# A change to a kernel

A Trainium2 kernel in Tile for eight cores. Each change is traced through the code before it is run; then its result is given, and at the end why.

## The inputs

From the reference program:

~~~python
D_MODEL = 1024
BATCH = 1
SEQ = 256
DEPTH = 2
GRID_W = 64
CTX_LEN = 256
N_MIXERS = 3
N_MOD = 6
EPS = 1e-6
S5_GROUP = 16
S5_GROUPS = D_MODEL // S5_GROUP
S5_STATE = 64
N_DIRS = 2
DT_MIN = 1e-3
DT_MAX = 1e-1
POOL_WINDOWS = (2, 4, 8, 16)
POOL_GROUPS = len(POOL_WINDOWS)
POOL_WIDTH = D_MODEL // POOL_GROUPS
FNET_GROUPS = 4
FNET_WIDTH = D_MODEL // FNET_GROUPS
D_FF = 2816
N_EXPERTS = 8
TOP_K = 2
D_FF_EXPERT = 3584
N_S5_LAYERS = (DEPTH - 1) // N_MIXERS + 1
N_POOL_LAYERS = (DEPTH - 2) // N_MIXERS + 1
N_FNET_LAYERS = (DEPTH - 3) // N_MIXERS + 1
N_DENSE_LAYERS = (DEPTH + 1) // 2
N_MOE_LAYERS = DEPTH // 2
kernel_name = "hybrid_s5_pool_fourier_moe_dit"
~~~

The reference program's inputs, by name, type and shape, before any split over the cores:

~~~text
x: bfloat16 [1, 256, 1024]
c: bfloat16 [1, 1024]
ctx: bfloat16 [1, 256, 1024]
c_ctx: bfloat16 [1024]
ada_w: bfloat16 [2, 1024, 6144]
ada_b: bfloat16 [2, 6144]
norm_mix: bfloat16 [2, 1024]
norm_ffn: bfloat16 [2, 1024]
norm_final: bfloat16 [1024]
s5_lambda_re: bfloat16 [1, 2, 64, 64]
s5_lambda_im: bfloat16 [1, 2, 64, 64]
s5_log_step: bfloat16 [1, 2, 64]
s5_b_re: bfloat16 [1, 2, 64, 64, 16]
s5_b_im: bfloat16 [1, 2, 64, 64, 16]
s5_c_re: bfloat16 [1, 2, 64, 16, 64]
s5_c_im: bfloat16 [1, 2, 64, 16, 64]
s5_d: bfloat16 [1, 1024]
s5_glu_w: bfloat16 [1, 1024, 1024]
s5_glu_b: bfloat16 [1, 1024]
pool_w: bfloat16 [1, 4, 256, 256]
pool_b: bfloat16 [1, 1024]
pool_scale: bfloat16 [1, 1024]
fnet_w: bfloat16 [0, 1024, 1024]
fnet_b: bfloat16 [0, 1024]
ffn_w_gate: bfloat16 [1, 1024, 2816]
ffn_w_up: bfloat16 [1, 1024, 2816]
ffn_w_down: bfloat16 [1, 2816, 1024]
moe_router: bfloat16 [1, 1024, 8]
moe_w_gate: bfloat16 [1, 8, 1024, 3584]
moe_w_up: bfloat16 [1, 8, 1024, 3584]
moe_w_down: bfloat16 [1, 8, 3584, 1024]
~~~

## The kernel

This version passes the check below. Parts that the changes do not touch are left out, as marked.

~~~python
import contextlib
import numpy as np
import ml_dtypes
import concourse.bass as bass
from concourse import mybir
DBG = None
BF = mybir.dt.bfloat16
F32 = mybir.dt.float32
ALU = mybir.AluOpType
ACTF = mybir.ActivationFunctionType
S3 = ("core_a", "core_b", "hbm")
EPS = 1e-6
def input_shard_spec():
    g = (None, None, S3)
    return {
        "s5_lambda_re": g + (None,),
        "s5_lambda_im": g + (None,),
        "s5_log_step": g,
        "s5_b_re": g + (None, None),
        "s5_b_im": g + (None, None),
        "s5_c_re": g + (None, None),
        "s5_c_im": g + (None, None),
        "s5_d": (None, S3),
        "s5_glu_w": (None, None, S3),
        "s5_glu_b": (None, S3),
        "ffn_w_gate": (None, None, S3),
        "ffn_w_up": (None, None, S3),
        "ffn_w_down": (None, S3, None),
        "moe_w_gate": (None, ("core_a", "core_b"), None, "hbm"),
        "moe_w_up": (None, ("core_a", "core_b"), None, "hbm"),
        "moe_w_down": (None, ("core_a", "core_b"), "hbm", None),
    }
def _consts():
    kk = np.tile(np.concatenate([7.0 - np.arange(8), [1.0, 8.0, 0.5], 8.0 * np.arange(64)]), (128, 1))
    kk[64:, 0:8] = np.arange(8)
    f32 = np.ascontiguousarray(kk.astype(np.float32))
    iota = np.tile(np.arange(256), (128, 1))
# ... lines 38 to 65 left out
def kernel(tc, ins, outs):
    nc = tc.nc
    V, A, PL, T, SP = nc.vector, nc.scalar, nc.gpsimd, nc.tensor, nc.sync
    out = outs[0]
    dep = mybir.DependencyInfo(mybir.DependencyClass.Sync, mybir.DependencyReason.DATA)
    def after(i, m):
        tc.add_manual_dep(i.ins, m.ins.name, dep, reason="pace")
        return i
    def dump(name, ap):
        if DBG is None:
            return
        t = nc.dram_tensor("dbg_" + name, list(ap.shape), ap.dtype, kind="Internal")
        DBG[name] = "dbg_" + name
        SP.dma_start(out=t[:] if len(ap.shape) == 1 else t[:], in_=ap)
    pid_sp = SP.partition_id()
    pid_v = V.partition_id()
    pid_p = PL.partition_id()
    cb_np, cs_np = _consts()
    cb_d = nc.inline_tensor(cb_np, name="cst_bf16")
    m4_d = nc.inline_tensor(np.ascontiguousarray(np.tile(np.eye(32), (4, 4)).astype(np.float32)), name="cst_m4")
    cs_d = nc.inline_tensor(cs_np, name="cst_shift")
    with (
        tc.sbuf_pool(name="P", bufs=1) as P,
        tc.sbuf_pool(name="RB", bufs=1) as RBP,
        tc.sbuf_pool(name="C", bufs=1) as C,
        tc.sbuf_pool(name="R", bufs=1) as R,
        tc.psum_pool(name="PSA", bufs=4) as PSA,
        tc.psum_pool(name="PSB", bufs=2) as PSB,
    ):
        def psa(shape=(128, 512), dt=F32):
            return PSA.tile(list(shape), dt, name="pa", tag="pa")
        def psb(shape=(128, 1024), dt=F32):
            return PSB.tile(list(shape), dt, name="pb", tag="pb")
        cur = {"A": 57344, "B": 114688, "G": 43008, "W": 28672}
        def ralloc(reg, shape, dt, name):
            n = int(np.prod(shape[1:])) * (4 if dt == F32 else 2)
            t = R.tile(list(shape), dt, name=name, tag=name, offset=cur[reg])
            cur[reg] += (n + 31) // 32 * 32
            lim = {"A": 114688, "B": 172032, "G": 57344, "W": 43008}[reg]
            assert cur[reg] <= lim, (name, cur[reg])
            return t
        def ct(shape, dt, name, off):
            return C.tile(list(shape), dt, name=name, tag=name, offset=off)
        def pt(shape, dt, name):
            return P.tile(list(shape), dt, name=name, tag=name)
        RB0 = RBP.tile([128, 2048], BF, name="RB0")
        RB1 = RBP.tile([128, 2048], BF, name="RB1")
        adag = RBP.tile([128, 8, 18], F32, name="adag")
        cball = pt([128, 1432], BF, "cb")
        kk = cball[:, 0:150].bitcast(F32)
        cb = cball[:, 152:1432]
        iota = cb[:, 1024:1280]
        ident = cb[:, 0:128]
        sel = cb[:, 128:256].rearrange("p (s c) -> p s c", s=2)
        poolm = cb[:, 256:768].rearrange("p (w c) -> p w c", w=4)
        tri = cb[:, 768:896]
        ones = cb[:, 896:1024]
        es = contextlib.ExitStack()
        cc = es.enter_context(tc.collective(replica_groups=[list(range(8))], shared_outs=[RB0[:], RB1[:], adag[:]], sems=13))
        def ag(dst, src, i, pat, rearr=False):
            kw = {"rearrange": pat} if rearr else {"repeat": pat}
            inc = cc.remote_dma_broadcast_einops(dst, src, remote_sem=cc.sems[i], **kw)
            return cc.wait_inc(cc.sems[i], inc, acquire=[dst])
        ccol = pt([128, 2, 8], BF, "ccol")
        lam = ralloc("G", [8, 2, 128], BF, "lam")
        lst = pt([8, 2], BF, "lst")
        dcolb = pt([128, 1], BF, "dcolb")
        Bsb = ralloc("G", [128, 2, 8, 16], BF, "Bsb")
        Csb = ralloc("G", [128, 2, 128], BF, "Csb")
        epsc = pt([128, 1], F32, "epsc")
        V.memset(epsc[:], EPS)
        mhalf = pt([128, 1], F32, "mhalf")
        V.memset(mhalf[:], -0.5)
        dum2 = pt([128, 1], F32, "dum2")
        zz = pt([128, 128], BF, "zz")
        V.memset(zz[:], 0.0)
        SP.dma_start(out=lst[:], in_=ins["s5_log_step"][0].rearrange("d g -> g d"))
        SP.dma_start(out=lam[:, 0, :].rearrange("g (d p) -> g d p", d=2), in_=ins["s5_lambda_re"][0].rearrange("d g p -> g d p"))
        SP.dma_start(out=lam[:, 1, :].rearrange("g (d p) -> g d p", d=2), in_=ins["s5_lambda_im"][0].rearrange("d g p -> g d p"))
        A.dma_start(out=cball[:, 0:280], in_=cb_d[:, 0:280])
        A.activation(dum2[:], mhalf[:], ACTF.Exp)
        SP.dma_start(out=ccol[:, 0, :], in_=ins["c_ctx"][:].rearrange("(p k) -> p k", k=8))
        SP.dma_start(out=ccol[:, 1, :], in_=ins["c"][0].rearrange("(p k) -> p k", k=8))
        X = ralloc("B", [128, 4, 1024], BF, "X")
        for d in range(2):
            for i, n in enumerate(("s5_b_re", "s5_b_im")):
                SP.dma_start(out=Bsb[64 * d : 64 * d + 64, i], in_=ins[n][0, d].rearrange("g p h -> p g h"))
        SP.dma_start(out=X[64:128], in_=ins["x"][0].rearrange("(p s) n -> p s n", s=4))
        for i, n in enumerate(("s5_c_re", "s5_c_im")):
            SP.dma_start(out=Csb[:, i, :].rearrange("q (d p) -> q d p", d=2), in_=ins[n][0].rearrange("d g h p -> (g h) d p"))
        wm = ralloc("A", [128, 8, 2, 128], BF, "wm")
        awv = [ins["ada_w"][l].rearrange("(p k) n -> p k n", k=8) for l in range(2)]
        SP.dma_start(out=wm[:, :, 0, :], in_=awv[0][:, :, bass.ds(pid_sp * 128, 128)])
        rowt = pt([1, 3, 128], BF, "rowt")
        SP.dma_start(out=rowt[:, 0, :], in_=ins["ada_b"][0:1, bass.ds(pid_sp * 128, 128)])
        SP.dma_start(out=rowt[:, 1, :], in_=ins["ada_b"][0:1, bass.ds(pid_sp * 128 + 1024, 128)])
        SP.dma_start(out=rowt[:, 2, :], in_=ins["norm_mix"][0:1, bass.ds(pid_sp * 128, 128)])
        SP.dma_start(out=wm[:, :, 1, :], in_=awv[0][:, :, bass.ds(pid_sp * 128 + 1024, 128)])
        SP.dma_start(out=cb[:, 128:1024], in_=cb_d[:, 280:1176])
        csh = ralloc("B", [128, 480], BF, "csh")
        SP.dma_start(out=dcolb[:], in_=ins["s5_d"][0].rearrange("(p o) -> p o", o=1))
        AN = (4, 5)
        awb = [ralloc("A", [128, 8, 128 * AN[l]], BF, "awb%d" % l) for l in range(2)]
        cur["A"] += 6144
        vr = ralloc("G", [50, 128], BF, "vr")
        def lawb(l, h):
            SP.dma_start(out=awb[l][:, 4 * h : 4 * h + 4], in_=awv[l][:, 4 * h : 4 * h + 4, bass.ds(pid_sp * (128 * AN[l]) + (6144 - 1024 * AN[l]), 128 * AN[l])])
        def lvb(l):
            SP.dma_start(out=vr[41 + 4 * l : 45 + 5 * l], in_=ins["ada_b"][l, bass.ds(pid_sp * (128 * AN[l]) + (6144 - 1024 * AN[l]), 128 * AN[l])].rearrange("(t p) -> t p", p=128))
        lawb(0, 0)
        lvb(0)
        lvb(1)
        SP.dma_start(out=vr[0:8], in_=ins["norm_mix"][1].rearrange("(k p) -> k p", p=128))
        lawb(0, 1)
        SP.dma_start(out=vr[8:24], in_=ins["norm_ffn"][:].rearrange("l (k p) -> (l k) p", p=128))
        SP.dma_start(out=vr[24:32], in_=ins["pool_b"][0].rearrange("(k p) -> k p", p=128))
        SP.dma_start(out=vr[32:40], in_=ins["pool_scale"][0].rearrange("(k p) -> k p", p=128))
        SP.dma_start(out=vr[40:41], in_=ins["s5_glu_b"][:])
# ... lines 184 to 186 left out
        SP.dma_start(out=gluw[:], in_=ins["s5_glu_w"][0].rearrange("(k p) n -> p k n", p=128))
# ... lines 188 to 190 left out
        SP.dma_start(out=wfg[:], in_=ins["ffn_w_gate"][0].rearrange("(k p) n -> p k n", p=128))
        SP.dma_start(out=wfu[:], in_=ins["ffn_w_up"][0].rearrange("(k p) n -> p k n", p=128))
        poolw = pt([128, 8, 256], BF, "poolw")
        SP.dma_start(out=wfd[:, 0:2], in_=ins["ffn_w_down"][0, 0:256].rearrange("(k p) n -> p k n", p=128))
        SP.dma_start(out=wfd[0:96, 2], in_=ins["ffn_w_down"][0, 256:352])
# ... lines 196 to 200 left out
        def load_gu(i, up, qs, m=None):
            wl, src, base, nm = (wu, usrc, 57344, "wu%d") if up else (wg, gsrc, 0, "wg%d")
            if wl[i] is None:
                wl[i] = R.tile([128, 8, 896], BF, name=nm % i, tag=nm % i, offset=base + 14336 * i)
            t = wl[i]
            for a_, b_ in qs:
                d_ = SP.dma_start(out=t[:, a_:b_], in_=src[i // 2][:, a_:b_, 896 * (i % 2) : 896 * (i % 2) + 896])
                if m is not None:
                    after(d_, m)
        FULL = ((0, 4), (4, 8))
        def load_d(p):
            t = R.tile([128, 28, 256], BF, name="wd%d" % p, tag="wd%d" % p, offset=114688 + 14336 * p)
            for a_, b_ in ((0, 14), (14, 28)) if p < 3 else ((0, 14), (14, 21), (21, 28)):
                SP.dma_start(out=t[:, a_:b_], in_=dsrc[a_ // 14][:, a_ % 14 : a_ % 14 + b_ - a_, 256 * p : 256 * p + 256])
            wd[p] = t
        def rsq(dst, src, n, shape, E_=PL):
            E_.tensor_scalar(dst, src, 1.0 / n, EPS, ALU.mult, ALU.add)
            PL.tensor_tensor(dst, dst, mhalf[:].to_broadcast(shape), ALU.pow)
        def warm(n, al=psa):
            wt_ = al()
            for _ in range(n):
                T.matmul(wt_[:, 0:512], ident, cb[:, 0:512], start=True, stop=True)
        ms = contextlib.ExitStack()
        ms.enter_context(tc.manual_schedule(engines={mybir.EngineType.PE, mybir.EngineType.Activation, mybir.EngineType.DVE, mybir.EngineType.SP, mybir.EngineType.Pool}))
        zi_ = ralloc("G", [128, 384], BF, "zi_")
        osel = pt([128, 2, 32], BF, "osel")
        PL.memset(zi_[:], 0.0)
        PL.dma_start(out=X[0:64], in_=ins["ctx"][0].rearrange("(p s) n -> p s n", s=4))
        PL.tensor_copy(zi_[:, 128:256], ident)
        PL.tensor_copy(osel[:, 0], zi_[:, bass.ds(pid_p * 32 + 128, 32)])
        PL.tensor_copy(osel[:, 1], zi_[:, bass.ds(pid_p * 32, 32)])
        lstb = ralloc("G", [8, 128], BF, "lstb")
        V.tensor_copy(lstb[:].rearrange("g (d p) -> g d p", d=2), lst[:].unsqueeze(2).to_broadcast([8, 2, 64]))
        pl_ = psa((128, 24), BF)
        for i, s in enumerate((lam[:, 0, :], lam[:, 1, :], lstb[:])):
            T.transpose(pl_[:, 8 * i : 8 * i + 8], s, ident[0:8, 0:8])
        lt = pt([128, 24], F32, "lt")
        V.tensor_copy(lt[:], pl_[:])
        lre, lim = lt[:, 0:8], lt[:, 8:16]
        sm = ralloc("G", [128, 16, 8], F32, "sm")
        _n = [0]
        def small():
            _n[0] += 1
            return sm[:, _n[0] - 1, :]
        step = small()
        A.activation(step, lt[:, 16:24], ACTF.Exp)
        a_, yb = small(), small()
        V.tensor_tensor(a_, lre, step, ALU.mult)
        V.scalar_tensor_tensor(yb, lim, 1.0 / (2 * np.pi), step, ALU.mult, ALU.mult)
        E = ralloc("G", [128, 8, 10], F32, "E")
        V.tensor_tensor(E[:], a_.unsqueeze(2).to_broadcast([128, 8, 10]), kk[:, 0:10].unsqueeze(1).to_broadcast([128, 8, 10]), ALU.mult)
        A.activation(E[:], E[:], ACTF.Exp)
        th = small()
        A.activation(th, a_, ACTF.Tanh, scale=0.5)
        sct = pt([128, 2, 8], F32, "sct")
        A.activation(sct[:], ccol[:], ACTF.Tanh, scale=0.5)
        MG = 12582912.0
        TPI = 6.283185
        ph = ralloc("A", [128, 2, 8, 64], F32, "ph")
        pr = ralloc("A", [128, 2, 8, 64], F32, "pr")
        phs = ralloc("G", [128, 2, 8, 11], F32, "phs")
        prs = ralloc("G", [128, 2, 8, 11], F32, "prs")
        def phase(E_, ph_, pr_, k0, k1):
            n = k1 - k0
            E_.tensor_tensor(ph_[:, 0], yb.unsqueeze(2).to_broadcast([128, 8, n]), kk[:, k0:k1].unsqueeze(1).to_broadcast([128, 8, n]), ALU.mult)
            E_.tensor_scalar(ph_[:, 1], ph_[:, 0], 0.25, None, ALU.add)
            E_.tensor_scalar(pr_[:], ph_[:], MG, -MG, ALU.add, ALU.add)
            E_.tensor_tensor(ph_[:], ph_[:], pr_[:], ALU.subtract)
        phase(V, phs, prs, 0, 11)
        V.memset(csh[:], 0.0)
        V.tensor_copy(csh[:, 112:240], ident)
        with nc.allow_low_precision("sums of at most one nonzero term"):
            V.tensor_reduce(csh[:, 464:480], ident.rearrange("p (a b) -> p b a", b=16), mybir.AxisListType.X, ALU.add)
        sc2 = pt([128, 2, 8], F32, "sc2")
        V.scalar_tensor_tensor(sc2[:], sct[:], 1.0, ccol[:], ALU.add, ALU.mult)
        sch = pt([128, 2, 8], BF, "sch")
        V.tensor_scalar(sch[:], sc2[:], 0.5, None, ALU.mult)
        scb = sch[:, 1]
        em1, t0 = small(), small()
        V.tensor_scalar(t0, th, -1.0, 1.0, ALU.mult, ALU.add)
        V.reciprocal(t0, t0)
        V.scalar_tensor_tensor(em1, th, 2.0, t0, ALU.mult, ALU.mult)
        nr, t1, t2, t3, t4, l2, kr, ki = [small() for _ in range(8)]
        V.tensor_tensor(l2, lre, lre, ALU.mult)
        V.tensor_tensor(t3, lim, lim, ALU.mult)
        V.tensor_tensor(l2, l2, t3, ALU.add)
        V.reciprocal(l2, l2)
        tr = ralloc("G", [128, 2, 8, 11], F32, "tr")
        A.activation(tr[:].rearrange("p a g k -> p (a g k)"), phs[:].rearrange("p a g k -> p (a g k)"), ACTF.Sin, scale=TPI)
        PW = ralloc("G", [128, 2, 8, 9], F32, "PW")
        V.tensor_tensor(PW[:, 0], E[:, :, 0:9], tr[:, 1, :, 0:9], ALU.mult)
        V.tensor_tensor(PW[:, 1], E[:, :, 0:9], tr[:, 0, :, 0:9], ALU.mult)
        Px = ralloc("A", [128, 2, 8, 8, 16], BF, "Px")
        for i in range(2):
            A.activation(Px[:, i], PW[:, i, :, 0:8].unsqueeze(3).to_broadcast([128, 8, 8, 16]), ACTF.Copy)
        Ct = ralloc("G", [128, 3, 8, 16], BF, "Ct")
        pc = psa((128, 256), BF)
# ... lines 298 to 305 left out
        V.tensor_tensor(t1, nr, lre, ALU.mult)
        V.tensor_tensor(t4, nr, lim, ALU.mult)
        V.tensor_tensor(t1, t1, t2, ALU.add)
        V.tensor_tensor(t3, t3, t4, ALU.subtract)
        V.tensor_tensor(kr, t1, l2, ALU.mult)
        V.tensor_tensor(ki, t3, l2, ALU.mult)
        Bb = ralloc("G", [128, 2, 8, 16], BF, "Bb")
        bt = ralloc("G", [128, 4, 8, 16], F32, "bt")
        krb, kib = kr.unsqueeze(2).to_broadcast([128, 8, 16]), ki.unsqueeze(2).to_broadcast([128, 8, 16])
        V.tensor_tensor(bt[:, 0], Bsb[:, 0], krb, ALU.mult)
        V.tensor_tensor(bt[:, 1], Bsb[:, 1], kib, ALU.mult)
        V.tensor_tensor(bt[:, 2], Bsb[:, 1], krb, ALU.mult)
        V.tensor_tensor(bt[:, 3], Bsb[:, 0], kib, ALU.mult)
        V.tensor_tensor(Bb[:, 0], bt[:, 0], bt[:, 1], ALU.subtract)
        V.tensor_tensor(Bb[:, 1], bt[:, 2], bt[:, 3], ALU.add)
        m1 = ralloc("A", [128, 8, 8, 16], BF, "m1")
        m2 = ralloc("A", [128, 8, 8, 16], BF, "m2")
        Bp = ralloc("A", [128, 2, 8, 8, 16], BF, "Bp")
        def bx(t):
            return t.unsqueeze(2).to_broadcast([128, 8, 8, 16])
        rot = ct([128, 2, 8, 64], BF, "rot", 0)
        phase(PL, ph, pr, 11, 75)
        sqs = ralloc("B", [128, 2, 1024], BF, "sqs")
        ss0 = pt([128, 4], F32, "ss0")
        for s in range(4):
            A.activation(sqs[:, s % 2, :], X[:, s, :], ACTF.Square, accum_out=ss0[:, s : s + 1])
        A.activation(Ct[:, 0:2].rearrange("p a g h -> p (a g h)"), pc[:], ACTF.Copy)
        A.activation(Ct[:, 2].rearrange("p g h -> p (g h)"), pc[:, 128:256], ACTF.Copy, scale=-1.0)
        inv0 = pt([128, 4], F32, "inv0")
        rsq(inv0[:, 0:3], ss0[:, 0:3], 1024, [128, 3])
        rsq(inv0[:, 3:4], ss0[:, 3:4], 1024, [128, 1])
        for i in range(2):
            V.tensor_tensor(m1[:], Px[:, 0], bx(Bb[:, i]), ALU.mult)
            V.tensor_tensor(m2[:], Px[:, 1], bx(Bb[:, 1 - i]), ALU.mult)
            V.tensor_tensor(Bp[:, i], m1[:], m2[:], ALU.subtract if i == 0 else ALU.add)
        xo = ralloc("B", [128, 4, 128], BF, "xo")
        V.tensor_copy(xo[:], X[:, :, bass.ds(pid_v * 128, 128)])
        rs_, rc_ = rot[:, 0], rot[:, 1]
        Asc = ct([128, 8, 64], F32, "Asc", 2048)
        PL.tensor_copy(Asc[:], E[:, :, 9:10].to_broadcast([128, 8, 64]))
        PL.memset(Asc[:, :, 0:1], 0.0)
        identf = pt([128, 128], F32, "identf")
        PL.tensor_copy(identf[:], ident)
        dgd = ralloc("A", [128, 128], BF, "dgd")
        V.tensor_scalar(dgd[:], ident, dcolb[:], None, ALU.mult)
        C1 = ralloc("A", [128, 2, 8, 16], BF, "C1")
        l1r, l1i = PW[:, 0, :, 8:9].to_broadcast([128, 8, 16]), PW[:, 1, :, 8:9].to_broadcast([128, 8, 16])
        pm = psa((128, 384))
        for j in range(2):
            for k in range(8):
                for c in range(2):
                    o = pm[64 * c : 64 * c + 64, 128 * j : 128 * j + 128]
                    T.matmul(o, sch[:, c, k : k + 1].to_broadcast([128, 64]), wm[:, k, j, :], start=(k == 0), stop=False)
            for c in range(2):
                T.matmul(pm[64 * c : 64 * c + 64, 128 * j : 128 * j + 128], ones[0:1, 0:64], rowt[:, j, :], start=False, stop=True)
        T.matmul(pm[:, 256:384], ones[0:1, :], rowt[:, 2, :], start=True, stop=True)
        modc = ralloc("G", [128, 3, 128], F32, "modc")
        A.activation(modc[:, 0], pm[:, 256:384], ACTF.Copy)
        A.activation(modc[:, 2], pm[:, 0:128], ACTF.Copy)
        V.scalar_tensor_tensor(modc[:, 1], pm[:, 128:256], 1.0, modc[:, 0], ALU.add, ALU.mult)
        u = ralloc("G", [128, 8, 4, 16], BF, "u")
        for s in range(4):
            V.scalar_tensor_tensor(u[:, :, s, :], xo[:, s, :].rearrange("p (g h) -> p g h", g=8), inv0[:, s : s + 1], modc[:, 1].rearrange("p (g h) -> p g h", g=8), ALU.mult, ALU.mult)
        V.tensor_tensor(u[:], u[:], modc[:, 2].rearrange("p (g h) -> p g h", g=8).unsqueeze(2).to_broadcast([128, 8, 4, 16]), ALU.add)
        PL.tensor_tensor(bt[:, 0], Ct[:, 0], l1r, ALU.mult)
        PL.tensor_tensor(bt[:, 1], Ct[:, 1], l1i, ALU.mult)
        PL.tensor_tensor(bt[:, 2], Ct[:, 0], l1i, ALU.mult)
        PL.tensor_tensor(bt[:, 3], Ct[:, 2], l1r, ALU.mult)
        PL.tensor_tensor(C1[:, 0], bt[:, 0], bt[:, 1], ALU.subtract)
        PL.tensor_tensor(C1[:, 1], bt[:, 3], bt[:, 2], ALU.subtract)
        CY = ralloc("B", [128, 2, 8, 8, 16], BF, "CY")
        rev = slice(None, None, -1)
        pn1 = ralloc("A", [128, 8, 8, 16], BF, "pn1")
        pn2 = ralloc("A", [128, 8, 8, 16], BF, "pn2")
        def cy(E_, n1, n2, i):
            E_.tensor_tensor(n1[:], Px[:, 0, :, rev], bx(C1[:, i]), ALU.mult)
            E_.tensor_tensor(n2[:], Px[:, 1, :, rev], bx(C1[:, 1 - i]), ALU.mult)
            E_.tensor_tensor(CY[:, i], n1[:], n2[:], ALU.add if i == 0 else ALU.subtract)
        cy(PL, pn1, pn2, 1)
        cy(V, m1, m2, 0)
        BpT = ralloc("B", [128, 8, 2, 128], BF, "BpT")
        for q in range(2):
            pb = psb((128, 4, 2, 128), BF)
            for g in range(4):
                for i in range(2):
                    T.transpose(pb[:, g, i, :], Bp[:, i, 4 * q + g].rearrange("p k h -> p (k h)"), ident)
            A.activation(BpT[:, 4 * q : 4 * q + 4].rearrange("p g i c -> p (g i c)"), pb[:].rearrange("p g i c -> p (g i c)"), ACTF.Copy)
        xT = ct([128, 64, 4], F32, "xT", 7680)
        px = psa((128, 4, 64), BF)
        for s in range(4):
            T.transpose(px[:, s, :], xo[64:128, s, :], ident[64:128, 64:128])
        U = ct([128, 8, 64], BF, "U", 4096)
        pu = psa((128, 8, 64))
        for g in range(8):
            for sh in range(2):
                T.matmul(pu[64 * sh : 64 * sh + 64, g, :], u[:, g].rearrange("p s h -> p (s h)"), sel[:, sh, :], start=True, stop=True)
        A.activation(U[:], pu[:], ACTF.Copy)
        A.activation(rot[:].rearrange("p a g k -> p (a g k)"), ph[:].rearrange("p a g k -> p (a g k)"), ACTF.Sin, scale=TPI)
        vc = pt([128, 50], F32, "vc")
        adao = pt([128, 9], F32, "adao")
        def ada_t(pa_, l, t):
            for k in range(8):
                T.matmul(pa_[:, t : t + 1], awb[l][:, k, 128 * t : 128 * t + 128], scb[:, k : k + 1], start=(k == 0), stop=False)
            c_ = 41 + 4 * l + t
            T.matmul(pa_[:, t : t + 1], vr[:], ident[0:50, c_ : c_ + 1], start=False, stop=True)
        def ada_out(pa_, l):
            a_, b_ = (0, 4) if l == 0 else (4, 9)
            i_ = A.activation(adao[:, a_:b_], pa_[:, 0 : b_ - a_], ACTF.Copy)
            ag(adag[:, :, a_:b_], adao[:, a_:b_], 8 * l, "R p f -> S p R f")
            return i_
        K2 = ralloc("W", [128, 2, 128], BF, "K2")
        def k2(d):
            pk = psa((128, 128))
            sl = slice(64 * d, 64 * d + 64)
            for g in range(8):
                o = pk[:, 16 * g : 16 * g + 16]
                T.matmul(o, Bp[sl, 0, g].rearrange("p k h -> p (k h)"), Ct[sl, 0, g], start=(g == 0), stop=False)
                T.matmul(o, Bp[sl, 1, g].rearrange("p k h -> p (k h)"), Ct[sl, 2, g], start=False, stop=(d == 1 and g == 7))
            if d == 0:
                T.matmul(pk[:], csh[:, 352:480], dgd[:], start=False, stop=True)
            return pk
        end_a = cur["A"]
        cur["A"] = 57344 + 28672
        Ssb = ralloc("A", [128, 2, 512], BF, "Ssb")
        w = ralloc("A", [128, 2, 512], BF, "w")
        tm = ralloc("A", [128, 4, 512], BF, "tm")
        cur["A"] = end_a
        G = ralloc("A", [128, 2, 8, 64], BF, "G")
        H = [ralloc("W", [128, 8, 32], BF, "H%d" % i) for i in range(2)]
# ... lines 435 to 437 left out
        for i in range(2):
            pS = psa((128, 8, 64))
            for g in range(8):
                T.matmul(pS[0:64, g, :], BpT[:, g, i, 0:64], U[:, g, :], start=True, stop=True)
                ur = U[:, g, :].rearrange("p (b c) -> p b c", b=2)[:, :, ::-1]
                T.matmul(pS[64:128, g, :], BpT[:, g, i, 64:128], ur, start=True, stop=True)
            A.activation(Ssb[:, i], pS[:].rearrange("p g c -> p (g c)"), ACTF.Copy)
        ada_t(pad0, 0, 0)
        ada_t(pad0, 0, 1)
        A.activation(K2[:, 1], pk0[:], ACTF.Copy)
        A.activation(xT[:], px[:].rearrange("p s c -> p c s"), ACTF.Copy)
        pk1 = k2(0)
        A.activation(K2[:, 0], pk1[:], ACTF.Copy)
        pT = psb((128, 8, 128))
        for t in range(8):
# ... lines 453 to 457 left out
        for h in range(2):
            A.activation(Tg[:, :, 4 * h : 4 * h + 4, :], pT[:, 4 * h : 4 * h + 4].rearrange("p t (g h) -> p g t h", g=8), ACTF.Copy)
        ada_t(pad0, 0, 2)
        ada_t(pad0, 0, 3)
# ... lines 462 to 485 left out
        FT = [(0, 128), (128, 128), (256, 96)]
        pYs = [psa((32, 4, 128)) for _ in range(2)]
        pbias = psa((128, 6))
        def bias_mm(i, wt):
            for f, (o, n) in enumerate(FT):
                for k in range(8):
                    T.matmul(pbias[0:n, 3 * i + f : 3 * i + f + 1], wt[:, k, o : o + n], shb[:, 0, k : k + 1], start=(k == 0), stop=(k == 7))
        def pyo(g):
            return pYs[g // 4][:, g % 4, :]
# ... lines 495 to 499 left out
        V.tensor_copy(ysb[0][:].rearrange("c t g h -> c g t h"), pYs[0][:].rearrange("c g (t h) -> c g t h", t=8))
        A.activation(ysb[1][:].rearrange("c t g h -> c g t h"), pYs[1][:].rearrange("c g (t h) -> c g t h", t=8), ACTF.Copy)
        V.tensor_copy(ada[:, 0, 16:48].rearrange("p (r t) -> p r t", r=8), adag[:, :, 0:4])
        shb = pt([128, 2, 8], BF, "shb")
        V.tensor_copy(shb[:, 0], ada[:, 0, 24:32])
# ... lines 505 to 511 left out
        zi = A.activation(z[:], pz[:].rearrange("p t c -> p c t"), ACTF.Gelu_apprx_tanh)
        zall = RB0[:].rearrange("p (r t) -> p r t", r=8)
        ag(zall, z[:].rearrange("p c t -> p (c t)"), 1, "R p f -> S p R f")
        after(SP.dma_start(out=poolw[:], in_=ins["pool_w"][0].rearrange("g (k p) n -> p (g k) n", p=128)), zi)
        r8 = ralloc("W", [8, 128, 8], BF, "r8")
        after(SP.dma_start(out=r8[:], in_=ins["moe_router"][0].rearrange("(k p) e -> k p e", p=128)), zi)
        after(SP.dma_start(out=cb[:, 1024:1280], in_=cb_d[:, 1176:1432]), zi)
# ... lines 519 to 521 left out
        own = pt([128, 4], F32, "own")
        V.tensor_copy(own[:], ada[:, 0, bass.ds(pid_v + 16, 25)][:, ::8])
        gm0h = pt([128, 1], F32, "gm0h")
        V.tensor_scalar(gm0h[:], own[:, 0:1], 0.5, None, ALU.mult)
# ... lines 526 to 528 left out
        V.memset(bcol[:], 0.0)
        def fold(E_, wt, k):
            if E_ is A:
                A.activation(wt[:, k], wt[:, k], ACTF.Copy, scale=wcols[:, 0, k : k + 1])
            else:
                V.tensor_scalar(wt[:, k], wt[:, k], wcols[:, 0, k : k + 1], None, ALU.mult)
# ... lines 535 to 550 left out
        gt = ct([128, 256], BF, "gt", 16896)
        A.activation(gt[:], pg[:], ACTF.Tanh, bias=glubh[:], scale=0.5)
        gq = ct([128, 256], F32, "gq", 15872)
        V.scalar_tensor_tensor(gq[:], gt[:], 1.0, z[:].rearrange("p c t -> p (c t)"), ALU.add, ALU.mult)
        h1b = ct([128, 256], BF, "h1b", 9728)
        hi_ = V.scalar_tensor_tensor(h1b[:], gq[:], gm0h[:], xT[:].rearrange("p c s -> p (c s)"), ALU.mult, ALU.add)
        hall = RB1[:].rearrange("p (r t) -> p r t", r=8)
        ag(hall, h1b[:], 2, "R p f -> S p R f")
        load_gu(0, False, ((5, 6),), hi_)
        for t in range(3, 5):
# ... lines 561 to 581 left out
        INV = ct([128, 256], F32, "INV", 14848)
        act = ct([128, 3, 256], BF, "act", 4096)
        V.tensor_tensor(sq[:, 0:5], hall[:, 0:5], hall[:, 0:5], ALU.mult)
        A.activation(sq[:, 5:8], hall[:, 5:8], ACTF.Square)
        p2s = []
        def gu(f, i, p2):
            o, n = FT[f]
            for k in range(8):
                T.matmul(p2[0:n, i, :], (wfg, wfu)[i][:, k, o : o + n], hall[:, k, :], start=(k == 0), stop=(k == 7))
# ... lines 591 to 597 left out
        ivf = pt([128, 2], F32, "ivf")
        A.activation(rs2[:], pss[:], ACTF.Sqrt, bias=epsc[:], scale=1.0 / 1024)
        A.activation(dum2[:], gt[:, 0:1], ACTF.Silu)
        V.reciprocal(ivf[:], rs2[:])
        V.tensor_copy(ada[:, 1, 8:48].rearrange("p (r t) -> p r t", r=8), adag[:, :, 4:9])
        gp = pt([128, 2, 8], F32, "gp")
        V.tensor_tensor(gp[:, 0], ada[:, 1, 16:24], vc[:, 32:40], ALU.mult)
# ... lines 605 to 607 left out
        for v in range(1, 2):
            PL.tensor_tensor(dgp[:, v], ident.unsqueeze(1).to_broadcast([128, 8, 128]), gp[:, v].unsqueeze(2).to_broadcast([128, 8, 128]), ALU.mult)
        for v in range(1):
            PL.tensor_tensor(dgp[:, v], ident.unsqueeze(1).to_broadcast([128, 8, 128]), gp[:, v].unsqueeze(2).to_broadcast([128, 8, 128]), ALU.mult)
        gu(0, 1, p0)
        pin = psa((128, 256))
        for tt in range(2):
            T.matmul(pin[:, 128 * tt : 128 * tt + 128], ivf[:, tt : tt + 1].to_broadcast([128, 128]), identf[:], start=True, stop=True)
        V.tensor_copy(INV[:], pin[:])
        p1 = psa((128, 2, 256))
# ... lines 618 to 624 left out
        gus = [C.tile([128, 2, 256], BF, name="gu_%d" % f, tag="gu_%d" % f, offset=(5632, 6656, 18944)[f]) for f in range(3)]
        def e1(f, p_):
            n = FT[f][1]
            V.tensor_tensor(gus[f][0:n], p_[0:n], INV[0:n].unsqueeze(1).to_broadcast([n, 2, 256]), ALU.mult)
            A.activation(gus[f][0:n, 0], gus[f][0:n, 0], ACTF.Silu, bias=bcol[0:n, f : f + 1])
        def e2(f):
            n = FT[f][1]
            V.scalar_tensor_tensor(act[0:n, f], gus[f][0:n, 1], bcol[0:n, 3 + f : 4 + f], gus[f][0:n, 0], ALU.add, ALU.mult)
# ... lines 633 to 643 left out
        def down(m, f):
            o, n = FT[f]
            d_ = pda[m][:] if m < 4 else pdb[m // 2 - 2][:, m % 2, 0:256]
            T.matmul(d_, wfd[0:n, f, m * 128 : m * 128 + 128], act[0:n, f], start=(f == 0), stop=(f == 2))
# ... lines 648 to 652 left out
        for m in range(4):
            if m % 2 == 0:
                A.activation(ffo[:, m], pda[m][:], ACTF.Copy)
            else:
                V.tensor_copy(ffo[:, m], pda[m][:])
        V.tensor_copy(ffo[:, 4:6], pdb[0][:, :, 0:256])
        fi_ = A.activation(ffo[:, 6:8], pdb[1][:, :, 0:256], ACTF.Copy)
        par = RB0[:].rearrange("p (r t) -> p r t", r=8)
        ag(par, ffo[:], 3, "R p S f -> S p R f", rearr=True)
        load_gu(2, False, ((7, 8),), fi_)
        load_gu(0, True, ((0, 3),), fi_)
        V.scalar_tensor_tensor(wcols[:, 1], ada[:, 1, 8:16], 1.0, vc[:, 0:8], ALU.add, ALU.mult)
        V.scalar_tensor_tensor(wcols[:, 2], ada[:, 1, 32:40], 1.0, vc[:, 16:24], ALU.add, ALU.mult)
        V.tensor_copy(shb[:, 1], ada[:, 1, 24:32])
        V.tensor_tensor(R9[:], r9f[:], wcols[:, 2].unsqueeze(2).to_broadcast([128, 8, 8]), ALU.mult)
        V.tensor_copy(R9o[:], R9[:, bass.ds(pid_v, 1), :])
        ph2 = psa((128, 2, 128))
        warm(2)
# ... lines 671 to 675 left out
        def pfold(k):
            g = k // 2
            V.scalar_tensor_tensor(poolw[:, k], poolw[:, k], wcols[:, 1, k : k + 1], pr2[:, 256 * g : 256 * g + 256], ALU.mult, ALU.mult)
# ... lines 679 to 688 left out
        def pw_t(q):
            pb = psb((128, 8, 128), BF)
            for j in range(8):
                m = 8 * q + j
                g, oc, ic = m // 4, (m // 2) % 2, m % 2
                T.transpose(pb[:, j], poolw[:, 2 * g + ic, 128 * oc : 128 * oc + 128], ident)
            A.activation(pwT[:, 8 * q : 8 * q + 8], pb[:], ACTF.Copy)
        h2o = ct([128, 2, 128], BF, "h2o", 5632)
        h2i = V.tensor_copy(h2o[:], ph2[:])
        h2 = RB1[:].rearrange("p (t c) -> p t c", t=2)
        ag(RB1[:].rearrange("p (t r c) -> p t r c", t=2, r=8), h2o[:], 4, "R p t f -> S p t R f")
        xb = pt([128, 18], F32, "xb")
        jk = ct([128, 2, 128], BF, "jk", 6656)
        for tt in range(2):
            A.activation(jk[:, tt], ph2[:, tt], ACTF.Square, accum_out=xb[:, tt : tt + 1])
        pw_t(0)
        ph2T = psa((128, 256), BF)
# ... lines 706 to 712 left out
        xbi = V.tensor_copy(xb[:, 2:18], plp[:])
        ag(adag[:], xb[:], 7, "R p f -> S p R f")
        load_gu(0, True, ((3, 8),), xbi)
        for i in range(1, 3):
# ... lines 717 to 746 left out
        ssl = pt([128, 18], F32, "ssl")
        V.tensor_reduce(ssl[:], adag[:].rearrange("p r f -> p f r"), mybir.AxisListType.X, ALU.add)
        iv2 = pt([128, 2], F32, "iv2")
        A.activation(iv2[:], ssl[:, 0:2], ACTF.Sqrt, bias=epsc[:], scale=1.0 / 1024)
        V.reciprocal(iv2[:], iv2[:])
        pmw = ct([128, 2, 4, 128], BF, "pmw", 0)
# ... lines 753 to 761 left out
        for q in range(4):
            pp = pps[q % 2][:, q // 2]
            if q % 2 == 0:
                A.activation(plt_[:, 2 * q : 2 * q + 2], pp, ACTF.Copy)
            else:
                V.tensor_copy(plt_[:, 2 * q : 2 * q + 2], pp)
# ... lines 768 to 796 left out
        def sqa(tt, hh):
            cs = (c0, c1)[hh]
            A.activation((scr3, scr5)[tt][:, cs], h3[:, tt, cs], ACTF.Square, accum_out=ss3[:, tt, hh : hh + 1])
        def sqv(tt, hh):
            cs = (c0, c1)[hh]
            V.scalar_tensor_tensor((scr3, scr5)[tt][:, cs], h3[:, tt, cs], 1.0, h3[:, tt, cs], ALU.mult, ALU.mult, accum_out=ss3[:, tt, hh : hh + 1])
        V.tensor_copy(h3[:, 0, c0], pmx[0][0][:])
        A.activation(h3[:, 0, c1], pmx[0][1][:], ACTF.Copy)
        V.tensor_copy(h3[:, 1, c0], pmx[1][0][:])
        sqa(0, 0)
        sqv(0, 1)
        A.activation(h3[:, 1, c1], pmx[1][1][:], ACTF.Copy)
        sqa(1, 0)
        sqv(1, 1)
# ... lines 811 to 815 left out
        V.tensor_tensor(iv3[:], ss3[:, :, 0], ss3[:, :, 1], ALU.add)
        A.activation(iv3[:], iv3[:], ACTF.Sqrt, bias=epsc[:], scale=1.0 / 1024)
        V.tensor_copy(rb[:], prb2)
        V.tensor_tensor(lgc[:], ssl[:, 2:18].rearrange("p (t e) -> p t e", t=2), rb[:, 8:16].unsqueeze(1).to_broadcast([128, 2, 8]), ALU.add)
        V.tensor_tensor(lgc[:], pl9, lgc[:], ALU.add)
        A.activation(h3o[:], pres, ACTF.Copy)
        A.activation(dum2[:], gm0h[:], ACTF.Silu)
        V.reciprocal(iv3[:], iv3[:])
# ... lines 824 to 829 left out
        for tt in range(2):
            V.max(mx[:, tt], lg[:, tt, 0:8])
        le = lg[:, :, bass.ds((pid_v // 2) * 2, 2)]
        V.tensor_tensor(selb[:], le, mx[:, :, 1:2].to_broadcast([128, 2, 2]), ALU.is_ge)
        V.tensor_tensor(rt[:, 3], selb[:], iv3[:].unsqueeze(2).to_broadcast([128, 2, 2]), ALU.mult)
        ppos = px_[:, 32:38].rearrange("p (n e) -> p n e", e=2)
        pgq = [psb((128, 4, 256))]
        def zfill(n):
            for h in range(n):
                T.matmul(pgq[0][:, 2 * (h % 2) : 2 * (h % 2) + 2].rearrange("p j t -> p (j t)"), zz[:], cb[:, 0:512], start=True, stop=True)
# ... lines 840 to 847 left out
        Pw = ct([128, 2, 2, 256], BF, "Pw", 17920)
        ni_ = pt([128, 2], mybir.dt.int32, "ni_")
        V.tensor_scalar(ni_[:, 0:2], ppos[:, 2], 1.0, None, ALU.max)
        V.tensor_copy(rt[:, 4], ppos[:, 0:2])
        for e in range(2):
            for tt in range(2):
                V.tensor_scalar(Pi[:, e, tt], iota, rt[:, 4, tt, e : e + 1], rt[:, 3, tt, e : e + 1], ALU.is_equal, ALU.mult)
        _, (nreg, nregb) = nc.values_load_multi_w_load_instructions(ni_[0:1, 0:2], engines=[mybir.EngineType.PE], min_val=1, max_val=256)
        sr1 = [T.shape_register(0), T.shape_register(3)]
        T.move_shape([sr1[0]], [[(1, nreg)]])
        sr2 = T.shape_register(1)
        sr3 = T.shape_register(2)
        def dmm2(o, l, r_, **kw):
            return T.matmul(o.shape_from_register(sr2), l, r_.shape_from_register(sr2), **kw)
        def dmm(e, o, l, r_, **kw):
            i_ = T.matmul(o.shape_from_register(sr1[e]), l, r_.shape_from_register(sr1[e]), **kw)
            return i_
        xs = [ct([128, 8, 256], BF, "xs", 0), RB1[:].rearrange("p (k t) -> p k t", k=8)]
        pgq.append(psb((128, 4, 256)))
        def gather(e):
# ... lines 868 to 876 left out
            for j in range(4):
                V.tensor_scalar(xs[e][:, j], pgq[0][:, j], wcols[:, 2, j : j + 1], ada[:, 1, 24 + j : 25 + j], ALU.mult, ALU.add)
                k = 4 + j
                A.activation(xs[e][:, k], pgq[1][:, j], ACTF.Identity, scale=wcols[:, 2, k : k + 1], bias=ada[:, 1, 24 + k : 25 + k])
        gather(0)
        T.move_shape([sr1[1]], [[(1, nregb)]])
        T.move_shape([sr2], [[(1, (((nreg + 127) // 128 + (nregb + 127) // 128) // 3) * 255 + 1)]])
        T.move_shape([sr3], [[(1, 512 - ((nreg + nregb + 382) // 512) * 511)]])
        V.tensor_tensor(rt[:, 0, 0], mx[:, :, 0], mx[:, :, 1], ALU.add)
        V.scalar_tensor_tensor(rt[:, 1], rt[:, 0, 0].unsqueeze(2).to_broadcast([128, 2, 2]), -0.5, le, ALU.mult, ALU.add)
        A.activation(rt[:, 2], rt[:, 1], ACTF.Tanh)
        V.tensor_scalar(rt[:, 2], rt[:, 2], 0.5, 0.5, ALU.mult, ALU.add)
# ... lines 889 to 929 left out
        nf4 = R.tile([128, 256], BF, name="nf4", tag="nf4", offset=57344)
        for q in range(4):
            SP.dma_start(out=nf4[32 * q : 32 * q + 32], in_=ins["norm_final"][256 * q : 256 * q + 256].partition_broadcast(32))
        m4 = R.tile([128, 128], F32, name="m4", tag="m4", offset=57856)
        SP.dma_start(out=m4[:], in_=m4_d[:])
        mo = R.tile([128, 8, 2, 3, 32], BF, name="mo", tag="mo", offset=0)
        mob = R.tile([128, 8, 2, 32], BF, name="mob", tag="mob", offset=3072)
        yT = R.tile([128, 8, 2, 256], BF, name="yT", tag="yT", offset=4096)
        yb_ = R.tile([128, 8, 4, 128], BF, name="yb", tag="yb", offset=14336)
        def dtile(m, e):
            if m < 6:
                return pgs[m % 4][:, e]
            return pgs[2][:, m - 6] if e == 0 else pgs[(3, 0)[m - 6]][:, 0]
        def fin_a(m, e0=0, e1=2):
# ... lines 944 to 947 left out
            else:
                A.activation(d_, src, ACTF.Copy, scale=sc)
            tp = psb((128, 2 * (e1 - e0), 128), BF)
            for e in range(e0, e1):
                for sl_ in range(2):
                    T.transpose(tp[:, 2 * (e - e0) + sl_], yT[:, m, e, 128 * sl_ : 128 * sl_ + 128], ident)
            if m in (0, 2, 4, 6):
                A.activation(yb_[:, m, 2 * e0 : 2 * e1], tp[:], ACTF.Copy)
            else:
                V.tensor_copy(yb_[:, m, 2 * e0 : 2 * e1], tp[:])
        def fin_s(m, po, e):
            for i in (2 * e, 2 * e + 1):
                (dmm2 if i % 2 else T.matmul)(po, yb_[:, m, i], pwt[:, i], start=(i == 0), stop=(i == 3))
        def fin_b(m, po=None):
            if po is None:
                po = psb((128, 256))[:]
                fin_s(m, po, 0)
            fin_s(m, po, 1)
            ov = mo[:, :, m % 2, m // 2, :] if m < 6 else mob[:, :, m % 2, :]
            iv_ = po.rearrange("p (s f) -> p s f", s=8)
            if m in (0, 2, 4, 7):
                V.tensor_copy(ov, iv_)
            else:
                A.activation(ov, iv_, ACTF.Copy)
        def busy(n):
            wt_ = psb()
            for _ in range(n):
                T.matmul(wt_[:, 0:512], ident, cb[:, 0:512], start=True, stop=True)
        def pace():
            wt_ = psb()
            T.matmul(wt_[:, 0:512].shape_from_register(sr3), ident, cb[:, 0:512].shape_from_register(sr3), start=True, stop=True)
        def dn(m, f):
            q, j = m // 2, m % 2
            e = f // 14
            dmm(e, dtile(m, e), wd[q][:, f, 128 * j : 128 * j + 128], am[f // 4][:, f % 4], start=(f % 14 == 0), stop=(f % 14 == 13))
# ... lines 983 to 997 left out
        fin_b(5)
        mpa = RB0[:, 0:1536].rearrange("p (r h x) -> p r h x", r=8, h=2)
        mpb = RB0[:, 1536:2048].rearrange("p (r h x) -> p r h x", r=8, h=2)
        ag(RB0[:, 0:1536].rearrange("p (r f) -> p r f", r=8), mo[:].rearrange("p s h q f -> p s (h q f)"), 5, "R p S f -> S p R f", rearr=True)
        pace()
        po67 = [pgs[1][:, 0], pgs[2][:, 0]]
# ... lines 1004 to 1017 left out
        fin_b(7, po67[1])
        rb5 = RB0[:, 1536:2048].rearrange("p (r f) -> p r f", r=8)
        inc5 = cc.remote_dma_broadcast_einops(rb5, mob[:].rearrange("p s h f -> p s (h f)"), remote_sem=cc.sems[9], rearrange="R p S f -> S p R f")
        ph4 = psa((128, 256))
        for h in range(2):
# ... lines 1023 to 1026 left out
        busy(2)
        cc.wait_inc(cc.sems[9], inc5, acquire=[rb5])
        for h in range(2):
            o = ph4[96:128, 128 * h : 128 * h + 128]
# ... lines 1031 to 1033 left out
        scr4 = R.tile([128, 256], BF, name="scr4", tag="scr4", offset=58368)
        h4o = R.tile([128, 256], BF, name="h4o", tag="h4o", offset=58880)
        ss4 = pt([128, 2], F32, "ss4")
        A.activation(scr4[:], ph4[:], ACTF.Square, accum_out=ss4[:, 0:1])
        psf = psa((128, 1))
        T.matmul(psf[:], m4[:], ss4[:, 0:1], start=True, stop=True)
        iv4 = pt([128, 1], F32, "iv4")
        tn = R.tile([128, 256], F32, name="tn", tag="tn", offset=59392)
        V.tensor_tensor(tn[:], ph4[:], nf4[:], ALU.mult)
        A.activation(iv4[:], psf[:], ACTF.Sqrt, bias=epsc[:], scale=1.0 / 1024)
        V.reciprocal(iv4[:], iv4[:])
        V.tensor_scalar(h4o[:], tn[:], iv4[:], None, ALU.mult)
        fins = [RB1[32 * i : 32 * i + 32].rearrange("p (r c) -> p r c", r=8) for i in range(4)]
        s6 = (6, 10, 11, 12)
        inc6 = [cc.remote_dma_broadcast_einops(fins[i], h4o[32 * i : 32 * i + 32], remote_sem=cc.sems[s6[i]], repeat="R p f -> S p R f") for i in range(4)]
        for i in range(4):
            cc.wait_inc(cc.sems[s6[i]], inc6[i], acquire=[fins[i]])
            (SP if i % 2 == 0 else A).dma_start(out=out[0, :, 256 * i : 256 * i + 256].rearrange("(r t) c -> t r c", t=32), in_=fins[i])
        ms.close()
        es.close()
~~~

## The check

Each version is built for the chip and then run in the instruction-level simulator with its race detector on. The run must end, and the outputs must be finite and agree with the reference within bounds. A version can fail by a data race, a semaphore race, a deadlock, NaN or inf, wrong values, a read of memory that it has not written, or a refusal by the build. The simulator fills memory that was never written with NaN and refuses most reads of bytes that still belong to an earlier tile. Tile gives a tile its slot at its first write; tiles of one tag take their slots in the order in which the code first writes them, while other ready work may be reordered; a deadlock over slots is found when the kernel is built.

## Change 1, to the kernel above

~~~diff
--- before.py
+++ after.py
@@ -13,6 +13,8 @@
 def input_shard_spec():
     g = (None, None, S3)
     return {
+        "x": g,
+        "ctx": g,
         "s5_lambda_re": g + (None,),
         "s5_lambda_im": g + (None,),
         "s5_log_step": g,
@@ -111,6 +113,7 @@
         RB0 = RBP.tile([128, 2048], BF, name="RB0")
         RB1 = RBP.tile([128, 2048], BF, name="RB1")
         adag = RBP.tile([128, 8, 18], F32, name="adag")
+        ssx = RBP.tile([128, 8, 4], F32, name="ssx")
         cball = pt([128, 1432], BF, "cb")
         kk = cball[:, 0:150].bitcast(F32)
         cb = cball[:, 152:1432]
@@ -121,12 +124,14 @@
         tri = cb[:, 768:896]
         ones = cb[:, 896:1024]
         es = contextlib.ExitStack()
-        cc = es.enter_context(tc.collective(replica_groups=[list(range(8))], shared_outs=[RB0[:], RB1[:], adag[:]], sems=13))
+        cc = es.enter_context(tc.collective(replica_groups=[list(range(8))], shared_outs=[RB0[:], RB1[:], adag[:], ssx[:]], sems=14))
         def ag(dst, src, i, pat, rearr=False):
             kw = {"rearrange": pat} if rearr else {"repeat": pat}
             inc = cc.remote_dma_broadcast_einops(dst, src, remote_sem=cc.sems[i], **kw)
             return cc.wait_inc(cc.sems[i], inc, acquire=[dst])
         ccol = pt([128, 2, 8], BF, "ccol")
+        xo = ralloc("B", [128, 4, 128], BF, "xo")
+        cur["B"] += 7168
         lam = ralloc("G", [8, 2, 128], BF, "lam")
         lst = pt([8, 2], BF, "lst")
         dcolb = pt([128, 1], BF, "dcolb")
@@ -143,14 +148,13 @@
         SP.dma_start(out=lam[:, 0, :].rearrange("g (d p) -> g d p", d=2), in_=ins["s5_lambda_re"][0].rearrange("d g p -> g d p"))
         SP.dma_start(out=lam[:, 1, :].rearrange("g (d p) -> g d p", d=2), in_=ins["s5_lambda_im"][0].rearrange("d g p -> g d p"))
         A.dma_start(out=cball[:, 0:280], in_=cb_d[:, 0:280])
+        A.dma_start(out=xo[64:128], in_=ins["x"][0].rearrange("(p s) n -> p s n", s=4))
         A.activation(dum2[:], mhalf[:], ACTF.Exp)
         SP.dma_start(out=ccol[:, 0, :], in_=ins["c_ctx"][:].rearrange("(p k) -> p k", k=8))
         SP.dma_start(out=ccol[:, 1, :], in_=ins["c"][0].rearrange("(p k) -> p k", k=8))
-        X = ralloc("B", [128, 4, 1024], BF, "X")
         for d in range(2):
             for i, n in enumerate(("s5_b_re", "s5_b_im")):
                 SP.dma_start(out=Bsb[64 * d : 64 * d + 64, i], in_=ins[n][0, d].rearrange("g p h -> p g h"))
-        SP.dma_start(out=X[64:128], in_=ins["x"][0].rearrange("(p s) n -> p s n", s=4))
         for i, n in enumerate(("s5_c_re", "s5_c_im")):
             SP.dma_start(out=Csb[:, i, :].rearrange("q (d p) -> q d p", d=2), in_=ins[n][0].rearrange("d g h p -> (g h) d p"))
         wm = ralloc("A", [128, 8, 2, 128], BF, "wm")
@@ -225,7 +229,7 @@
         zi_ = ralloc("G", [128, 384], BF, "zi_")
         osel = pt([128, 2, 32], BF, "osel")
         PL.memset(zi_[:], 0.0)
-        PL.dma_start(out=X[0:64], in_=ins["ctx"][0].rearrange("(p s) n -> p s n", s=4))
+        PL.dma_start(out=xo[0:64], in_=ins["ctx"][0].rearrange("(p s) n -> p s n", s=4))
         PL.tensor_copy(zi_[:, 128:256], ident)
         PL.tensor_copy(osel[:, 0], zi_[:, bass.ds(pid_p * 32 + 128, 32)])
         PL.tensor_copy(osel[:, 1], zi_[:, bass.ds(pid_p * 32, 32)])
@@ -252,6 +256,11 @@
         A.activation(E[:], E[:], ACTF.Exp)
         th = small()
         A.activation(th, a_, ACTF.Tanh, scale=0.5)
+        sqs = ralloc("B", [128, 4, 128], BF, "sqs")
+        cur["B"] += 4096
+        ss0 = pt([128, 4], F32, "ss0")
+        for s in range(4):
+            A.activation(sqs[:, s], xo[:, s, :], ACTF.Square, accum_out=ss0[:, s : s + 1])
         sct = pt([128, 2, 8], F32, "sct")
         A.activation(sct[:], ccol[:], ACTF.Tanh, scale=0.5)
         MG = 12582912.0
@@ -260,11 +269,15 @@
         pr = ralloc("A", [128, 2, 8, 64], F32, "pr")
         phs = ralloc("G", [128, 2, 8, 11], F32, "phs")
         prs = ralloc("G", [128, 2, 8, 11], F32, "prs")
-        def phase(E_, ph_, pr_, k0, k1):
+        def phase(E_, ph_, pr_, k0, k1, mid=None, late=None):
             n = k1 - k0
             E_.tensor_tensor(ph_[:, 0], yb.unsqueeze(2).to_broadcast([128, 8, n]), kk[:, k0:k1].unsqueeze(1).to_broadcast([128, 8, n]), ALU.mult)
+            if mid:
+                mid()
             E_.tensor_scalar(ph_[:, 1], ph_[:, 0], 0.25, None, ALU.add)
             E_.tensor_scalar(pr_[:], ph_[:], MG, -MG, ALU.add, ALU.add)
+            if late:
+                late()
             E_.tensor_tensor(ph_[:], ph_[:], pr_[:], ALU.subtract)
         phase(V, phs, prs, 0, 11)
         V.memset(csh[:], 0.0)
@@ -324,22 +337,16 @@
         def bx(t):
             return t.unsqueeze(2).to_broadcast([128, 8, 8, 16])
         rot = ct([128, 2, 8, 64], BF, "rot", 0)
-        phase(PL, ph, pr, 11, 75)
-        sqs = ralloc("B", [128, 2, 1024], BF, "sqs")
-        ss0 = pt([128, 4], F32, "ss0")
-        for s in range(4):
-            A.activation(sqs[:, s % 2, :], X[:, s, :], ACTF.Square, accum_out=ss0[:, s : s + 1])
+        inv0 = pt([128, 4], F32, "inv0")
+        sst = pt([128, 4], F32, "sst")
+        V.tensor_reduce(sst[:], ssx[:].rearrange("p r s -> p s r"), mybir.AxisListType.X, ALU.add)
+        phase(PL, ph, pr, 11, 75, lambda: ag(ssx[:], ss0[:], 13, "R p f -> S p R f"), lambda: rsq(inv0[:], sst[:], 1024, [128, 4]))
         A.activation(Ct[:, 0:2].rearrange("p a g h -> p (a g h)"), pc[:], ACTF.Copy)
         A.activation(Ct[:, 2].rearrange("p g h -> p (g h)"), pc[:, 128:256], ACTF.Copy, scale=-1.0)
-        inv0 = pt([128, 4], F32, "inv0")
-        rsq(inv0[:, 0:3], ss0[:, 0:3], 1024, [128, 3])
-        rsq(inv0[:, 3:4], ss0[:, 3:4], 1024, [128, 1])
         for i in range(2):
             V.tensor_tensor(m1[:], Px[:, 0], bx(Bb[:, i]), ALU.mult)
             V.tensor_tensor(m2[:], Px[:, 1], bx(Bb[:, 1 - i]), ALU.mult)
             V.tensor_tensor(Bp[:, i], m1[:], m2[:], ALU.subtract if i == 0 else ALU.add)
-        xo = ralloc("B", [128, 4, 128], BF, "xo")
-        V.tensor_copy(xo[:], X[:, :, bass.ds(pid_v * 128, 128)])
         rs_, rc_ = rot[:, 0], rot[:, 1]
         Asc = ct([128, 8, 64], F32, "Asc", 2048)
         PL.tensor_copy(Asc[:], E[:, :, 9:10].to_broadcast([128, 8, 64]))
@@ -364,8 +371,10 @@
         A.activation(modc[:, 2], pm[:, 0:128], ACTF.Copy)
         V.scalar_tensor_tensor(modc[:, 1], pm[:, 128:256], 1.0, modc[:, 0], ALU.add, ALU.mult)
         u = ralloc("G", [128, 8, 4, 16], BF, "u")
+        xn = ralloc("B", [128, 4, 128], F32, "xn")
         for s in range(4):
-            V.scalar_tensor_tensor(u[:, :, s, :], xo[:, s, :].rearrange("p (g h) -> p g h", g=8), inv0[:, s : s + 1], modc[:, 1].rearrange("p (g h) -> p g h", g=8), ALU.mult, ALU.mult)
+            A.activation(xn[:, s], xo[:, s, :], ACTF.Copy, scale=inv0[:, s : s + 1])
+        V.tensor_tensor(u[:], xn[:].rearrange("p s (g h) -> p g s h", g=8), modc[:, 1].rearrange("p (g h) -> p g h", g=8).unsqueeze(2).to_broadcast([128, 8, 4, 16]), ALU.mult)
         V.tensor_tensor(u[:], u[:], modc[:, 2].rearrange("p (g h) -> p g h", g=8).unsqueeze(2).to_broadcast([128, 8, 4, 16]), ALU.add)
         PL.tensor_tensor(bt[:, 0], Ct[:, 0], l1r, ALU.mult)
         PL.tensor_tensor(bt[:, 1], Ct[:, 1], l1i, ALU.mult)
~~~

### Trace

1. The diff, in order.
 - `"x": g`, `"ctx": g`: both inputs become per-core column shards, 1024/8 = 128 columns.
 - `ssx = RBP.tile([128, 8, 4], F32)`: new 128-byte-per-partition buffer; it joins `shared_outs`, and sems goes from 13 to 14.
 - `xo` is allocated early in region B with `cur["B"] += 7168`; `X` is removed. Its loads become an A DMA into `xo[64:128]` and a PL DMA into `xo[0:64]`.
 - `sqs` becomes [128,4,128] and moves up beside `th`; `ss0` moves with it. Four ACT squares read `xo`.
 - `phase` gains `mid` and `late` callbacks.
 - `inv0`, `sst`, a V reduce of `ssx`, and a PL `phase` call carrying the broadcast on sem 13 and the `rsq`. The old squares, `rsq` calls and V copy into `xo` go.
 - `xn` (F32, region B) is written by four ACT scaled copies; one V multiply then writes `u`.

2. Shards. Do the load shapes match? `ins["x"][0]` is [256,128]; `"(p s) n -> p s n"` with s=4 gives [64,4,128], matching `xo[64:128]`. `ctx` is the same for `xo[0:64]`. The removed V copy took columns `pid_v * 128` to +128 of the full rows. This matches a shard as long as shard order is core order, which the `"s5_d": (None, S3)` shard and the 128-column `pid_sp` slices already rely on. In the printed lines every later reader uses `xo`, not `X`: the squares, `xn`, and `px` from `xo[64:128]`. No printed line still names `X`.

3. Region B. `xo` is 4·128·2 = 1024 bytes, and 1024 + 7168 = 8192, exactly the old `X` (4·1024·2). `csh` therefore stays at 122880. `sqs` is 1024 bytes, +4096 = 5120, equal to the old `sqs` (4096) plus the old `xo` (1024). `xn` adds 4·128·4 = 2048. The printed sum is 8192 + 960 + 5120 + 2048 + 4096 (`CY`) + 4096 (`BpT`), about 24.5 KB of 57344. Some lines are left out, but each allocation is bounded by the assert and the growth is small. `ssx` adds 128 bytes and `sst` 16. Nothing here suggests a refusal.

4. `xo` writers before readers. `A.dma_start(out=xo[64:128]...)` precedes the manual schedule, and `PL.dma_start(out=xo[0:64]...)` is issued early on PL. Both are written before the first square is traced, so Tile records read-after-write for each and waits on the completions. Neither DMA transposes, casts or touches PSUM, and the issuing engines are legal. Closed.

5. Squares. For s=0, `sqs[:, 0]` and `ss0[:, 0:1]`; for s=3, `sqs[:, 3]` and `ss0[:, 3:4]`. Each sums 128 squares, so `ss0` is a partial sum over this core's columns. Eight such partials make 1024 columns, so the divisor 1024 in `rsq(inv0[:], sst[:], 1024, [128, 4])` is right if `sst` holds the sum over ranks. The arithmetic closes.

6. Broadcast shapes and semaphore. `ag(ssx[:], ss0[:], 13, "R p f -> S p R f")` has source [128,4] and destination [128,8,4], the form used for `adag` with sem 7. Index 13 is valid with `sems=14`. Printed uses are 0 or 8 (`8 * l`), 1 to 5, 7, 9, and `s6 = (6, 10, 11, 12)`; none uses 13. No second increment source is visible.

7. Who writes `ssx` before its first read? The lines in trace order are:
 `V.tensor_reduce(sst[:], ssx[:].rearrange("p r s -> p s r"), ...)`
 `phase(PL, ph, pr, 11, 75, lambda: ag(ssx[:], ss0[:], 13, ...), lambda: rsq(...))`
 The lambda body does not run until `phase` reaches `if mid: mid()`, which is after `phase` has been entered, hence after the `tensor_reduce` call has already been traced. So the reduce is recorded first and the `ag` second.

8. Could the schedule repair the order? DVE and Pool are both named in `tc.manual_schedule(engines={...})`, and Tile tracks dependencies from the access history at each instruction. At the reduce, no memset or earlier `ag` targets `ssx`; its only earlier mention is `shared_outs=[RB0[:], RB1[:], adag[:], ssx[:]]`. The later `ag` thus depends on the read, not the reverse. Its `wait_inc(..., acquire=[dst])` is traced after the reduce, so it can order later readers of `ssx`, of which the printed lines contain none, but not the reduce.

9. Does the reduce at least run late enough by chance? On V it follows the `Bb` products, with no wait on sem 13. Even when late, the broadcast into `ssx` comes after the read in dependency order. Whether a peer's write is held by a ready signal until this read ends depends on the collective's protocol, which the Trainium skill does not describe. If held, there is no race and the bytes are certainly unwritten; if not held, a race is also possible. In the held case, the reduce reads 32 fp32 values per partition that nothing has ever written.

10. What follows if the read is not refused? The fill is NaN, so `sst` is NaN in all four columns. `late` computes `inv0 = pow(NaN, -0.5)`, `xn` scales by it, `u` becomes NaN, then `U` through the matmuls. The fault would spread to the output. The read is the earlier event, so a memory-state failure outranks the NaN.

11. Pool order in `phase`. `mid` sits after PL's first multiply and `late` after the two `tensor_scalar` ops. `rsq` uses PL for both of its ops, reading `sst`, which V wrote, with a tracked cross-engine wait. V's reduce waits on nothing from PL's later work, so no cycle appears. The broadcast needs `ss0` from ACT, whose squares need the `xo` loads.

12. `xn`. `A.activation(xn[:, s], xo[:, s, :], ACTF.Copy, scale=inv0[:, s : s + 1])` uses a [128,1] pointer scale, which ScalarE accepts. The V multiply reads `xn` viewed as [128,8,4,16] and `modc[:, 1]` broadcast to that shape; both are SBUF at partition 0, output `u` likewise. This matches the old per-s form. Legal.

13. Weighing. Steps 2 to 6 and 11 to 12 close. The fault is steps 7 and 8: `ssx` is read before the only operation that fills it, in the traced order on every schedule. The expected first failure is a read of memory never written. A NaN report is second, a race on peer writes third, and a builder complaint about reading an unwritten tile is also conceivable.

Verdict before the run: it reads memory that it has not written, or goes out of bounds (chance of passing: 4 in 100).

### Result

The version read memory that it had not written, or went out of bounds.

~~~text
concourse.bass_interp.WorkerFailure: Worker process crashed during simulation: 1 (exit code 1), 3 (exit code 1), 4 (exit code 1), 5 (exit code 1), 6 (exit code 1), 7 (exit code 1), 8 (exit code 1)
Worker 1 raised RuntimeError: Attempt to read data for sbuf tensor ssx_121 (id: 9) accessed memory that's uninitialized
(The other workers' errors are in this exception's `raised`, and on stderr.)
~~~

## Trying a fix

Steps 7 and 8 found this fault. The message names "sbuf tensor ssx_121 (id: 9)", worker 1's uninitialized read; `V.tensor_reduce(sst[:], ssx[:]...)` is its reader. The reduce must be traced after `ag(ssx[:], ss0[:], 13, ...)` and before `rsq`, hence inside the `mid` callback.

~~~diff
--- before.py
+++ after.py
@@ -340,6 +340,8 @@
         inv0 = pt([128, 4], F32, "inv0")
         sst = pt([128, 4], F32, "sst")
-        V.tensor_reduce(sst[:], ssx[:].rearrange("p r s -> p s r"), mybir.AxisListType.X, ALU.add)
-        phase(PL, ph, pr, 11, 75, lambda: ag(ssx[:], ss0[:], 13, "R p f -> S p R f"), lambda: rsq(inv0[:], sst[:], 1024, [128, 4]))
+        def ssum():
+            ag(ssx[:], ss0[:], 13, "R p f -> S p R f")
+            V.tensor_reduce(sst[:], ssx[:].rearrange("p r s -> p s r"), mybir.AxisListType.X, ALU.add)
+        phase(PL, ph, pr, 11, 75, ssum, lambda: rsq(inv0[:], sst[:], 1024, [128, 4]))
         A.activation(Ct[:, 0:2].rearrange("p a g h -> p (a g h)"), pc[:], ACTF.Copy)
         A.activation(Ct[:, 2].rearrange("p g h -> p (g h)"), pc[:, 128:256], ACTF.Copy, scale=-1.0)
~~~

The reduce now follows `wait_inc` with `acquire=[dst]`, so it waits for all eight partial sums, and `rsq` follows it. VectorE keeps its printed order; the send needs `ss0`, whose squares need the `xo` loads, so no cycle appears. No space is added. The remaining risk is a fault hidden so far: the new shards, semaphore 13, or a left-out line that still expects the old layout. Those look sound, so a pass is likely. Chance of passing: 88 in 100.

The patched version passed the check.

The run confirms that the patched version passes in the simulator; it was not run on a chip. The patch cures the fault and keeps the whole change. The cause's "hence inside the `mid` callback" is too narrow: the start of `late`, ahead of `rsq`, meets the same two bounds. The reduce still precedes the `Bp` multiplies on VectorE, so they queue behind its wait without reading `ssx`.

## Why change 1 failed

The deciding rule comes from the settled meaning of `wait_inc`: as used here it executes nothing by itself, and `acquire=[dst]` makes this core's later accesses of the buffer wait for the count, not its earlier ones. Before the change `rsq` read `ss0`, which local squares recorded earlier had filled. On a chip, too, nothing would make the failing version's reduce wait for the broadcast, so it could sum leftover SBUF contents and give a wrong `inv0` (not run).

The trace in hindsight. The forecast before the first run was right. Steps 7 and 8 decided it, and they hold. Step 9 left open whether a peer's write is held back until the read; the message reports only the uninitialized read, so a race stays undecided. Steps 3 and 6 leaned partly on left-out lines for space and semaphore use; the patched version keeps those allocations and sem 13, which settles both for the simulator.

To carry over. When a remote broadcast and its `wait_inc` are placed in a callback, check that each read that needs the sent values is recorded after the callback has run, or inside it after the `wait_inc`, since `wait_inc` with `acquire` guards later accesses, not earlier ones.
